# A change to a kernel

A Trainium2 kernel in raw Bass. Each change is traced through the code before it is run; then its result is given, and at the end why.

## The inputs

From the reference program:

~~~python
D_MODEL = 1024
BATCH = 1
SEQ = 256
DEPTH = 1
N_MEM = 256
D_MIX = D_MODEL
HEAD_DIM = 64
NSA_HEADS = 8
NSA_KV_HEADS = 2
NSA_WIDTH = NSA_HEADS * HEAD_DIM
NSA_KV_WIDTH = NSA_KV_HEADS * HEAD_DIM
CONV_WIDTH = D_MIX - NSA_WIDTH
CONV_K = 3
CMP_LEN = 32
CMP_STRIDE = 16
CMP_HIDDEN = 256
SEL_LEN = 64
N_SEL = 16
WINDOW = 512
Q_BLK = 128
ROPE_THETA = 10000.0
XATTN_HEADS = 4
XATTN_HEAD_DIM = D_MODEL // XATTN_HEADS
N_EXPERTS = 32
TOP_K = 4
D_FF = D_MODEL
SWIGLU_LIMIT = 7.0
SWIGLU_ALPHA = 1.702
MOE_BLK = 128
RMS_EPS = 1e-5
NEG_INF = -1e30
FORCED = 1e30
IN_SIZES = (NSA_WIDTH, NSA_KV_WIDTH, NSA_KV_WIDTH, NSA_KV_WIDTH, NSA_KV_WIDTH, NSA_KV_WIDTH, NSA_KV_WIDTH, 3 * NSA_HEADS, CONV_WIDTH, CONV_WIDTH, CONV_WIDTH)
IN_COLS = NSA_WIDTH + 6 * NSA_KV_WIDTH + 3 * NSA_HEADS + 3 * CONV_WIDTH
kernel_name = 'hymba_nsa_shortconv_moe_block'
~~~

The reference program's inputs, by name, type and shape:

~~~text
x: float32 [1, 256, 1024]
mem: float32 [1, 256, 1024]
positions: int32 [1, 256]
g_mix_norm: float32 [1, 1024]
w_mix_in: float32 [1, 1024, 2840]
cmp_pos_k: float32 [1, 32, 64]
cmp_pos_v: float32 [1, 32, 64]
cmp_w1_k: float32 [1, 2048, 256]
cmp_b1_k: float32 [1, 256]
cmp_w2_k: float32 [1, 256, 64]
cmp_w1_v: float32 [1, 2048, 256]
cmp_b1_v: float32 [1, 256]
cmp_w2_v: float32 [1, 256, 64]
conv_w: float32 [1, 3, 512]
g_nsa_out: float32 [1, 512]
g_conv_out: float32 [1, 512]
w_mix_out: float32 [1, 1024, 1024]
g_xattn_norm: float32 [1, 1024]
g_mem_norm: float32 [1, 1024]
w_xq: float32 [1, 1024, 1024]
w_xkv: float32 [1, 1024, 2048]
w_xo: float32 [1, 1024, 1024]
g_moe_norm: float32 [1, 1024]
w_router: float32 [1, 1024, 32]
b_router: float32 [1, 32]
w_gate_up: float32 [1, 32, 1024, 2048]
b_gate_up: float32 [1, 32, 2048]
w_down: float32 [1, 32, 1024, 1024]
b_down: float32 [1, 32, 1024]
g_final: float32 [1024]
~~~

## The kernel

This version passes the check below. Parts that the changes do not touch are left out, as marked.

~~~python
import math
import numpy as np
import concourse.bass as bass
from concourse import mybir
from contextlib import ExitStack
F32 = mybir.dt.float32
F32R = mybir.dt.float32r
BF16 = mybir.dt.bfloat16
I32 = mybir.dt.int32
ALU = mybir.AluOpType
ACT = mybir.ActivationFunctionType
AX = mybir.AxisListType.X
P = 128
BANK = 512
D = 1024
S = 256
T = S // P
KC = D // P
HD = 64
G, J = 2, 4
NSA = G * J * HD
ROWC = 1304
CONVW = 512
CC = CONVW // P
NCMP, CSTR, CLEN, CHID = 15, 16, 32, 256
MC = CLEN * HD // P
XH, XD = 4, 256
E = 32
# ... lines 29 to 32 left out
RING = 11
FILLS = 6
# ... lines 35 to 45 left out
    def link(ins, sem=None):
        sem = default if sem is None else sem
        key = id(sem)
        count[key] = count.get(key, 0) + 1
        ins.then_inc(sem, 1)
        eng.wait_ge(sem, count[key])
    return link
def trunk(nc, x, mem, positions, g_mix_norm, w_mix_in, cmp_pos_k, cmp_pos_v, cmp_w1_k, cmp_b1_k,
# ... lines 54 to 57 left out
    with ctx:
        def sb(name, shape, dt=F32):
            return ctx.enter_context(nc.sbuf_tensor(name, shape, dt))
        def sem(name):
            return ctx.enter_context(nc.semaphore(name))
# ... lines 63 to 70 left out
        R = sb("R", [P, 24576])
        XM = sb("XM", [P, 4096])
        MK = sb("MK", [P, 2048 + SMALL])
        convT = sb("convT", [P, CC, S])
        A = sb("A", [P, 8192])
        H = sb("H", [P, T, D])
        XMT = sb("XMT", [P, 4096])
        QK = sb("QK", [P, 4096])
# ... lines 79 to 81 left out
        XS = XM[:, 0:2048].rearrange("p (t n) -> p t n", t=T)
# ... lines 83 to 85 left out
        MV = mem_raw
        xtf, mtf = XMT[:, 0:2048], XMT[:, 2048:4096]
        XT = xtf.rearrange("p (k n) -> p k n", k=KC)
# ... lines 89 to 91 left out
        w_out = R[:, 0:8192].rearrange("p (k n) -> p k n", k=KC)
        w_xv = R[:, 0:8192].rearrange("p (k n) -> p k n", k=KC)
        w_o2 = R[:, 16384:24576].rearrange("p (h k n) -> p h k n", h=2, k=KC)
# ... lines 95 to 111 left out
        ident = sb("ident", [P, P])
        prm_rows = early_sb([R_END, P])
        prm = sb("prm", [P, R_END + KC])
        ones = sb("ones", [P, 1])
# ... lines 116 to 125 left out
        QA, KA = QK[:, 0:2048], QK[:, 2048:4096]
# ... lines 127 to 144 left out
        csm = early_sb([P, 16])
        gmx = early_sb([P, KC])
        w_rt = early_sb([P, KC, E])
# ... lines 148 to 150 left out
        x_lo = XMT_p[:, 0:2048].rearrange("p (k n) -> p k n", k=KC)
        m_hi = XMT_p[:, 2048:4096].rearrange("p (k n) -> p k n", k=KC)
# ... lines 153 to 158 stand in the diff
                return R, 10240 + kc * 3 * CONVW + (0, 2, 1)[q] * CONVW
            return (R if q < 5 else A), kc * D + ((q - 3) % 2) * BANK
        def raw(u):
            base, at = unit_raw(u)
            return base[:, at:at + BANK]
        def low(u):
# ... lines 165 to 170 stand in the diff
            i = u % 4 if u < UNITS_X else u % HIB
            return (R_p[:, 8192 + i * BANK:8192 + (i + 1) * BANK] if i < 4
# ... lines 173 to 179 stand in the diff
        u_sb = QA[:, 1024:2048].rearrange("p (t n) -> p t n", t=T)
        b_sb = xsf[:, 0:1024].rearrange("p (t n) -> p t n", t=T)
        conv_y = convT[:]
        sq = QA[:, 0:1024].rearrange("p (t c n) -> p t c n", t=T, c=4)
# ... lines 184 to 195 left out
        Pcf = tail[:, 3584:4096]
        Pc = Pcf.rearrange("p (a c) -> p a c", c=32)[:, :, 0:NCMP]
# ... lines 198 to 200 left out
        wo_lo = R_p[:, 0:8192].rearrange("p (k n) -> p k n", k=KC)
        wo_hi = R_p[:, 8192:16384].rearrange("p (k n) -> p k n", k=KC)
# ... lines 203 to 211 left out
        KV_AFTER = {0: 0, 2: 2, 4: 4, 6: 6}
# ... lines 213 to 225 stand in the diff
        b_prt = A[0:96, 4096:4096 + BW // 2].bitcast(BF16)
        gcl, ucl, sgm, hmf, orow = (A[:, 5632 + 512 * i:6144 + 512 * i] for i in range(5))
# ... lines 228 to 233 stand in the diff
        selT = cvf[:, 512:768]
# ... lines 235 to 267 left out
        def bank(i, n=1):
            return ps[:, i * BANK:(i + n) * BANK]
# ... lines 270 to 272 left out
        pe_unit, act_uhi, dve_ulo = sem("pe_unit"), sem("act_uhi"), sem("dve_ulo")
# ... lines 274 to 278 left out
        ld_c1, ld_out, ld_xv, ld_xk, ld_q2, ld_o2 = (sem("ld_c1"), sem("ld_out"), sem("ld_xv"),
# ... lines 280 to 286 left out
        pool_bias = sem("pool_bias")
# ... lines 288 to 292 left out
        act_rows = sem("act_rows")
# ... lines 294 to 300 stand in the diff
                                                           sem("dve_hx"), sem("act_hs"), sem("dve_hT"))
# ... lines 302 to 307 left out
        pe_pv, act_osq = sem("pe_pv"), sem("act_osq")
        pe_ss, act_sst, pe_mo, dve_h1 = sem("pe_ss"), sem("act_sst"), sem("pe_mo"), sem("dve_h1")
        pe_two, dve_two, act_two = sem("pe_two"), sem("dve_two"), sem("act_two")
        act_sp, dve_sp = sem("act_sp"), sem("dve_sp")
        act_rt, dve_rt = sem("act_rt"), sem("dve_rt")
        pe_s2, dve_m2, act_e2, dve_sum2 = sem("pe_s2"), sem("dve_m2"), sem("act_e2"), sem("dve_sum2")
        pe_xo, dve_h2 = sem("pe_xo"), sem("dve_h2")
        pe_lg, dve_ng, act_gx, dve_g, pe_cnt, dve_flg = (sem("pe_lg"), sem("dve_ng"), sem("act_gx"), sem("dve_g"),
                                                        sem("pe_cnt"), sem("dve_flg"))
        arrived = [sem(f"arrived{i}") for i in range(RING)]
        freed = sem("freed")
        m_selx, m_selg, m_bsel, m_gath, m_xg = sem("m_selx"), sem("m_selg"), sem("m_bsel"), sem("m_gath"), sem("m_xg")
        m_gcl, m_swi, m_sg, m_h = sem("m_gcl"), sem("m_swi"), sem("m_sg"), sem("m_h")
        m_tr, m_hT, m_sgT, m_sTc, m_bias, m_o = (sem("m_tr"), sem("m_hT"), sem("m_sgT"), sem("m_sTc"), sem("m_bias"),
                                                 sem("m_o"))
        m_y, m_xr, m_xT = sem("m_y"), sem("m_xr"), sem("m_xT")
# ... lines 324 to 335 left out
        CNV_GROUP = [(0, 2), (0, 2), (1, 3), (1, 3), (1, 3), (2, 3), (2, 3), (2, 3)]
# ... lines 337 to 347 stand in the diff
            if j < GU_FILLS:
                return FILLS * A_EXP + (k - A_EXP) * GU_FILLS + j
# ... lines 350 to 360 left out
        with nc.Block() as block:
            @block.sync
            def _(sp):
# ... lines 364 to 406 left out
                for n in range(2):
                    sp.dma_start(w_o2[:, n], chunked(w_xo[0, :, n * BANK:(n + 1) * BANK])).then_inc(ld_o2, 16)
                def fill(e, j, slot):
                    if j < GU_FILLS:
                        src = w_gate_up[0, e, j * 2 * P:(j + 1) * 2 * P, :].rearrange("o (p c) n -> p (o c n)", c=2)
                    else:
                        f = (j - GU_FILLS) * 4 * P
# ... lines 414 to 420 stand in the diff
                            with sp.Fori(0, ROUNDS - 1) as r:
                                on = sp.value_load(flg[0:1, bass.ds(r + 1, 1)], min_val=0, max_val=1)
                                with sp.If(on > 0):
                                    with sp.Fori(0, E) as e:
                                        for i in range(FILLS):
                                            sp.wait_ge(g_freed, r * (E * FILLS) + e * FILLS + i + 1)
                                            fill(bass.ds(e, 1), i, spare_slot(i)).then_inc(g_arr[i % SPARE], 16)
                            sp.wait_ge(g_done, 1)
                    if n == 2:
                        sp.wait_ge(pe_two, TWO["q", 1])
                        for i, src in enumerate((b_gate_up, b_down)):
# ... lines 432 to 446 stand in the diff
                    if n >= RING:
                        sp.wait_ge(freed, n - RING + 1)
                    if n == FILLS * E - 1:
                        f = (j - GU_FILLS) * 4 * P
                        halves = w_down[0, k:k + 1, f:f + 4 * P, :].rearrange("o (p h c) n -> p h (o c n)", h=2, c=2)
                        sp.dma_start(ring[ring_slot(k, j)][:, 0:2 * D], halves[:, 0]).then_inc(arrived[ring_slot(k, j)], 16)
                        sp.dma_start(ring[ring_slot(k, j)][:, 2 * D:4 * D], halves[:, 1]).then_inc(ld_last, 16)
# ... lines 454 to 463 left out
            def _(pool):
# ... lines 465 to 478 left out
                                        base=-(CLEN - 1), pattern=[[P, T]], channel_multiplier=1).then_inc(pool_cst, 1)
# ... lines 480 to 494 stand in the diff
                    pool.wait_ge(ld_bias[i], 16 * 3)
# ... lines 496 to 518 left out
            def _(act):
                link = links(act, act_seq)
                def root(t, src, junk):
                    link(nc.scalar.activation(junk, src, ACT.Square, accum_out=ss[:, t:t + 1]))
                    return nc.scalar.activation(rst[:, t:t + 1], ss[:, t:t + 1], ACT.Sqrt, bias=eps[:], scale=1.0 / D)
# ... lines 524 to 542 left out
                def unit_high(u):
                    q, kc = u // KC, u % KC
                    if q < 3:
                        act.wait_ge(ld_cnv[CNV_GROUP[kc][0]], 16 * CNV_GROUP[kc][1])
                    elif q < 5:
# ... lines 548 to 559 stand in the diff
# ... lines 560 to 739 left out
                def second(what, t, b, dst, scale=None):
                    act.wait_ge(pe_two, TWO[what, t])
                    nc.scalar.activation(dst, bank(b), ACT.Copy, scale=1.0 if scale is None else scale).then_inc(act_two, 1)
                def split_high(what, t, dst):
                    act.wait_ge(pe_two, TWO[what, t])
                    for h in range(2):
                        nc.scalar.copy(dst[:, 4 * h:4 * h + 4, :], bank(4 * t + h).rearrange("p (c n) -> p c n", c=4)).then_inc(act_sp, 1)
# ... lines 747 to 753 stand in the diff
                    return x[:, t, 4:8, :].rearrange("p c n -> p (c n)")
                for u in range(UNITS + 4, UNITS + 8):
                    unit_high(u)
                for t in range(T):
                    act.wait_ge(dve_h1, T + t + 1)
                    root(t, H[:, t, :], sq_junk[t]).then_inc(act_rt, 1)
# ... lines 760 to 764 left out
                second("q", 0, 3, XS[:, 0, BANK:D], rst[:, 0:1])
                second("qT", 0, 1, last_half(qT2, 0))
                act.wait_ge(dve_rt, 2)
                second("q", 1, 7, XS[:, 1, BANK:D], rst[:, 1:2])
                def exps2(t):
                    act.wait_ge(dve_m2, t + 1)
                    act.wait_ge(pe_two, TWO["qT", t])
                    for h in range(XH):
                        nc.scalar.activation(P2[:, t, h, :], bank(4 * t + 2, 2)[:, h * S:(h + 1) * S], ACT.Exp,
                                             bias=cnm[:, XH * t + h:XH * t + h + 1], scale=XD ** -0.5,
                                             accum_out=csm[:, XH * t + h:XH * t + h + 1]).then_inc(act_e2, 1)
                second("qT", 1, 5, last_half(qT2, 1))
                def pv_second(t):
                    act.wait_ge(pe_two, TWO["pv", t])
                    act.wait_ge(dve_sum2, t + 1)
                    for h in (2, 3):
                        ins = nc.scalar.activation(XS[:, t, h * XD:(h + 1) * XD], bank(4 * t + 3)[:, (h - 2) * XD:(h - 1) * XD],
# ... lines 782 to 799 stand in the diff
# ... lines 800 to 803 left out
                def expert(k):
                    act.wait_ge(m_gcl, k + 1)
                    nc.scalar.activation(sgm, gcl, ACT.Sigmoid, scale=ALPHA).then_inc(m_sg, 1)
                    if k + 1 < E:
                        act.wait_ge(m_gath, k + 2)
                        nc.scalar.copy(hmf, bank(X_BANK)).then_inc(m_xr, 1)
                    act.wait_ge(m_tr, k + 1)
# ... lines 811 to 817 stand in the diff
                with act.If(more > 0):
                    with act.Fori(0, ROUNDS - 1) as r:
                        on = act.value_load(flg[0:1, bass.ds(r + 1, 1)], min_val=0, max_val=1)
                        with act.If(on > 0):
                            with act.Fori(0, E) as e:
# ... lines 823 to 827 left out
# ... lines 828 to 833 stand in the diff
                nc.scalar.copy(hmf, bank(X_BANK)).then_inc(m_xr, 1)
                act.wait_ge(m_tr, A_EXP + 1)
# ... lines 836 to 851 left out
            def _(dve):
# ... lines 853 to 863 left out
                def row_low(kc, cols=range(3)):
                    base, part, at = ROW_AT[kc]
                    for n in cols:
                        w = min(BANK, ROWC - n * BANK)
                        dve.wait_ge(act_rhi, 3 * kc + n + 1)
                        V.tensor_tensor(part[:, at + n * BANK:at + n * BANK + w], base[:, at + n * BANK:at + n * BANK + w],
# ... lines 870 to 876 stand in the diff
                        V.tensor_tensor(low(u), raw(u), high(u), ALU.subtract).then_inc(dve_ulo, 1)
                x_low(0, (0,))
# ... lines 879 to 1024 left out
                    link(V.tensor_copy(vc[:], bank(7)[:, 256:256 + HD]), dve_ckv)
# ... lines 1026 to 1032 stand in the diff
                                "p (j c) -> p j c", j=J), HD ** -0.5,
                                cmask[:, t, :].unsqueeze(1).to_broadcast([P, J, NCMP]), ALU.mult, ALU.add))
                    link(V.tensor_reduce(cnm[:], Pc, AX, ALU.max))
                    link(V.tensor_tensor(Pc, Pc, cnm[:].unsqueeze(2).to_broadcast([P, 16, NCMP]), ALU.subtract), dve_cx)
                def cmp_weigh():
# ... lines 1038 to 1044 stand in the diff
                    link(V.tensor_tensor(Pc, Pc, csm[:].unsqueeze(2).to_broadcast([P, 16, NCMP]), ALU.mult), dve_cp)
# ... lines 1046 to 1134 left out
                for u in range(UNITS + 2, UNITS + 4):
                    unit_low(u)
                dve.wait_ge(act_sst, 2)
# ... lines 1138 to 1144 stand in the diff
                    dve.wait_ge(pe_two, TWO[what, t])
                    V.tensor_copy(dst, bank(b)).then_inc(dve_two, 1)
                def reciprocal_root(t, i):
                    dve.wait_ge(act_rt, T * i + t + 1)
                    link(V.reciprocal(rst[:, t:t + 1], rst[:, t:t + 1]), dve_rt)
                def first_half(x, t):
                    return x[:, t, 0:4, :].rearrange("p c n -> p (c n)")
                def split_low(what, t, high, low):
                    for h in range(2):
                        dve.wait_ge(act_sp, SPLIT[what, t] + h + 1)
                        V.tensor_tensor(low[:, 4 * h:4 * h + 4, :], bank(4 * t + h).rearrange("p (c n) -> p c n", c=4),
                                        high[:, 4 * h:4 * h + 4, :], ALU.subtract).then_inc(dve_sp, 1)
# ... lines 1157 to 1165 left out
                for t in range(T):
# ... lines 1167 to 1176 left out
                    for u in range(*((UNITS + 8, UNITS + 12), (UNITS + 14, UNITS + 16))[t]):
                        unit_low(u)
                q_rows(0)
                first("qT", 0, 0, first_half(qT2, 0))
                q_rows(1)
                first("qT", 1, 4, first_half(qT2, 1))
                max2(0)
                def pv_first(t):
                    dve.wait_ge(act_e2, XH * (t + 1))
                    c = slice(XH * t, XH * (t + 1))
                    link(V.reciprocal(csm[:, c], csm[:, c]), dve_sum2)
                    dve.wait_ge(pe_two, TWO["pv", t])
                    V.tensor_tensor(XS[:, t, 0:BANK].rearrange("p (h n) -> p h n", h=2),
                                    bank(4 * t + 2).rearrange("p (h n) -> p h n", h=2),
                                    csm[:, XH * t:XH * t + 2].unsqueeze(2).to_broadcast([P, 2, XD]), ALU.mult
# ... lines 1192 to 1204 stand in the diff
                    dve.wait_ge(pe_lg, t + 1)
# ... lines 1206 to 1212 left out
                    link(V.scalar_tensor_tensor(eq[:, t, :], cum[:, t, :], need[:, t:t + 1], eq[:, t, :], ALU.is_le, ALU.mult))
# ... lines 1214 to 1223 stand in the diff
                dve.wait_ge(pool_moe, 9)
# ... lines 1225 to 1268 left out
                def expert(k):
                    dve.wait_ge(freed, FILLS * k + GU_FILLS)
                    V.tensor_scalar(gcl, bank(G_BANK), LIM, None, ALU.min).then_inc(m_gcl, 1)
                    V.tensor_scalar(ucl, bank(U_BANK), LIM, -LIM, ALU.min, ALU.max).then_inc(m_swi, 1)
                    dve.wait_ge(m_gcl, k + 1)
                    dve.wait_ge(m_swi, 2 * k + 1)
                    V.scalar_tensor_tensor(ucl, ucl, 1.0, gcl, ALU.add, ALU.mult).then_inc(m_swi, 1)
                    dve.wait_ge(m_swi, 2 * k + 2)
                    dve.wait_ge(m_sg, k + 1)
                    V.tensor_tensor(ucl, ucl, sgm, ALU.mult).then_inc(m_h, 1)
                    if k + 1 < E:
                        dve.wait_ge(m_xT, k + 2)
                        xg_out(xgT).then_inc(m_xg, 1)
                    dve.wait_ge(m_sgT, k + 1)
                    V.tensor_copy(selT, bank(G_BANK)[:, 0:S]).then_inc(m_sTc, 1)
                    if k + 2 < E:
                        for ins in build_selx(selx, col(k + 2)):
                            ins.then_inc(m_selx, 1)
                    if k + 1 < E:
                        for ins in build_selg(selg, col(k + 1), col(k + 1)):
# ... lines 1289 to 1300 stand in the diff
                    with dve.Fori(0, ROUNDS - 1) as r:
                        on = dve.value_load(flg[0:1, bass.ds(r + 1, 1)], min_val=0, max_val=1)
                        with dve.If(on > 0):
                            with dve.Fori(0, E) as e:
# ... lines 1305 to 1318 left out
                                V.scalar_tensor_tensor(ucl, ucl, 1.0, gcl, ALU.add, ALU.mult).then_inc(g_swi, 1)
                                dve.wait_ge(g_swi, r * (2 * E) + e * 2 + 2)
                                dve.wait_ge(g_sg, r * (2 * E) + e * 2 + 2)
# ... lines 1322 to 1327 stand in the diff
                    dve.wait_ge(m_gcl, k + 1)
                    dve.wait_ge(m_swi, 2 * k + 1)
                    V.scalar_tensor_tensor(ucl, ucl, 1.0, gcl, ALU.add, ALU.mult).then_inc(m_swi, 1)
# ... lines 1331 to 1356 left out
            def _(pe):
                mm = nc.tensor.matmul
                def tr(dst, src):
                    k = src.shape[0]
                    return nc.tensor.transpose(dst, src, ident[0:k, 0:k])
# ... lines 1362 to 1373 left out
                def split_mm(o, hi, lo, whi, wlo, kc):
                    mm(o, hi, whi, start=(kc == 0), stop=False)
                    mm(o, lo, whi, start=False, stop=False)
                    return mm(o, hi, wlo, start=False, stop=(kc == KC - 1))
# ... lines 1378 to 1486 left out
                def p_transposes(n):
# ... lines 1488 to 1493 left out
                    for g in range(G):
                        for k in range(2):
                            for b in range(t + 1):
                                i = k * (t + 1) + b
# ... lines 1498 to 1514 stand in the diff
                    last.then_inc(pe_ss, 1)
# ... lines 1516 to 1547 left out
                def cmp_scores():
                    pe.wait_ge(dve_ckv, 2)
                    for t in range(T):
                        for j in range(J):
                            for g in range(G):
                                gp = slice(g * HD, (g + 1) * HD)
                                at = 384 + t * 60 + j * 15
                                last = mm(bank(3 + 4 * g)[:, at:at + 15], qT[gp, j, t * P:(t + 1) * P], kcT[gp, :], start=True, stop=True)
# ... lines 1556 to 1568 stand in the diff
# ... lines 1569 to 1614 left out
                for n in range(T * J):
# ... lines 1616 to 1639 left out
                    if n == 7:
# ... lines 1641 to 1647 stand in the diff
# ... lines 1648 to 1654 left out
# ... lines 1655 to 1661 stand in the diff
                pe.wait_ge(dve_tlo, CC + 2 * J)
# ... lines 1663 to 1665 left out
                def eight_transposes(what, t, src):
                    for c in range(KC):
                        last = tr(bank(4 * t + c // 4)[:, (c % 4) * P:(c % 4 + 1) * P], src[:, c * P:(c + 1) * P])
                    last.then_inc(pe_two, 1)
                def ready(what, t):
                    pe.wait_ge(dve_two, EVICT[what, t])
                    pe.wait_ge(act_two, EVICT[what, t])
                def query_rows(t, n):
                    for c in range(KC):
                        u = UNITS + n * KC + c
                        if c % 4 == 0:
                            pe.wait_ge(dve_sp, SPLIT["h1T", t] + c // 4 + 1)
                        if t == 0:
                            pe.wait_ge(dve_ulo, u + 1)
# ... lines 1680 to 1693 stand in the diff
# ... lines 1694 to 1696 left out
                query_rows(0, 1).then_inc(pe_two, 1)
# ... lines 1698 to 1720 left out
                def pv2(t):
# ... lines 1722 to 1726 left out
                    last.then_inc(pe_two, 1)
# ... lines 1728 to 1730 left out
# ... lines 1731 to 1759 stand in the diff
# ... lines 1760 to 1762 left out
                pe.wait_ge(dve_h2, 4)
                four_transposes(1, H[:, 1, :])
                router(0, range(4, KC)).then_inc(pe_lg, 1)
# ... lines 1766 to 1820 left out
                def scatter(t, selT=selT, orow=orow):
                    for s in range(2):
                        last = mm(bank(Y_BANK + 2 * t + s), selT[s * SLOTS:(s + 1) * SLOTS, t * P:(t + 1) * P],
                                  orow[s * SLOTS:(s + 1) * SLOTS, :], start=False, stop=False, skip_group_check=True)
                    return last
# ... lines 1826 to 1828 left out
# ... lines 1829 to 1834 stand in the diff
                        pe.wait_ge(m_sTc, k)
                    bias(G_BANK, 0, bsel)
                    pe.wait_ge(m_xg, k + 1)
                    bias(U_BANK, FF, bsel)
                    for j in range(GU_FILLS):
                        pe.wait_ge(arrived[ring_slot(k, j)], ring_at(k, j))
                        gate_up(j, xgT, ring[ring_slot(k, j)]).then_inc(freed, 1)
                    if k + 1 < E:
                        pe.wait_ge(m_selx, T * (k + 2))
                        gather(selx).then_inc(m_gath, 1)
# ... lines 1845 to 1856 stand in the diff
                        gather_transposes().then_inc(m_xT, 1)
                    pe.wait_ge(m_h, k + 1)
                    h_transposes().then_inc(m_tr, 1)
                    pe.wait_ge(m_selg, T * (k + 1))
                    sel_transposes(selg).then_inc(m_sgT, 1)
                    pe.wait_ge(m_hT, k + 1)
                    bias(O_BANK, 2 * FF, bsel).then_inc(m_bias, 1)
                    for i in range(FILLS - GU_FILLS):
# ... lines 1865 to 1876 stand in the diff
                        on = pe.value_load(flg[0:1, bass.ds(r + 1, 1)], min_val=0, max_val=1)
                        with pe.If(on > 0):
                            with pe.Fori(0, E) as e:
# ... lines 1880 to 1895 left out
                                for i in range(FILLS - GU_FILLS):
                                    j = GU_FILLS + i
                                    pe.wait_ge(g_arr[j % SPARE], r * (32 * E) + e * 32 + 16 * (j // SPARE + 1))
                                    down(i, ring[spare_slot(j)]).then_inc(g_freed, 1)
                                pe.wait_ge(g_o, r * E + e + 1)
                                pe.wait_ge(g_sTc, r * E + e + 1)
# ... lines 1902 to 1907 stand in the diff
# ... lines 1908 to 1910 left out
                    for j in range(GU_FILLS):
                        pe.wait_ge(arrived[ring_slot(k, j)], ring_at(k, j))
                        gate_up(j, xgT, ring[ring_slot(k, j)]).then_inc(freed, 1)
# ... lines 1914 to 1969 left out
~~~

## The check

Each version is built for the chip and then run in the instruction-level simulator with its race detector on. The run must end, and the outputs must be finite and agree with the reference within bounds. A version can fail by a data race, a semaphore race, a deadlock, NaN or inf, wrong values, a read of memory that it has not written, or a refusal by the build. The simulator fills memory that was never written with NaN and refuses most reads of bytes that still belong to an earlier tile. The race detector takes semaphore waits and drains, with what follows from them, as order. Queue order serves between TensorE's matmuls and transposes, except in the row-tile case below; on another engine it does not order a compute instruction's write after an earlier compute instruction's read, whatever the distance. It also counts as data races, when nothing orders them, two engines on one PSUM bank and 32-partition quadrant, reads included; two matmuls from different row tiles of one tiling mode into one bank and quadrant; and two Pool instructions in which different Q7 cores both read or both write the same 16 partitions, the cores being counted from each operand's start partition. A wait on an engine's compute instruction covers its earlier compute instructions. Most reads of SBUF or PSUM bytes last written under another tensor's name are refused, padding included.

## Change 1, to the kernel above

~~~diff
--- before.py
+++ after.py
@@ -153,6 +153,8 @@
         m_lo = MV_p.rearrange("p (k n) -> p k n", k=KC)
         def unit_raw(u):
             q, kc = u // KC, u % KC
+            if u >= UNITS_O:
+                return R, 16384 + (u - UNITS_O) * BANK
             if u >= UNITS:
                 return A, kc * D + (q - 7) * BANK
             if q < 3:
@@ -165,6 +167,8 @@
             base, at = unit_raw(u)
             return (R_p if base is R else A_p)[:, at:at + BANK]
         def high(u):
+            if u >= UNITS_O:
+                return QK_p[:, u % KC * BANK:(u % KC + 1) * BANK]
             if u >= UNITS:
                 at = (12288, 4096)[u // KC - 7] + u % KC * BANK
                 return R_p[:, at:at + BANK]
@@ -173,7 +177,7 @@
                     else XMT_p[:, (i - 4) * BANK:(i - 3) * BANK])
         def slot_free(u):
             return u - 3 if u < UNITS_X + 4 else max(u - HIB + 1, UNITS_X)
-        UNITS_X, UNITS_V, UNITS = 3 * KC, 5 * KC, 7 * KC
+        UNITS_X, UNITS_V, UNITS, UNITS_O = 3 * KC, 5 * KC, 7 * KC, 9 * KC
         UNIT_BANKS = [(3, 7), (2, 6), (1, 5), (3, 7), (2, 6), (2, 6), (2, 6)]
         cvw = convT[:].rearrange("p c n -> p (c n)")
         kraw = cvw[:, 0:768].rearrange("p (t k n) -> p t k n", t=T, k=3)
@@ -213,13 +217,14 @@
         assert U_FIRST + sum(U_AT.values()) == 4 * KC
         P2 = xsf.rearrange("p (t h n) -> p t h n", t=T, h=XH)
         qT2 = QA[:, :].rearrange("p (t c n) -> p t c n", t=T, c=KC)
-        oT2 = mtf.rearrange("p (t c n) -> p t c n", t=T, c=KC)
+        o_hi = XMT_p[:, 2048:4096].rearrange("p (t c n) -> p t c n", t=T, c=KC)
+        o_lo = XMT_p[:, 0:2048].rearrange("p (t c n) -> p t c n", t=T, c=KC)
         h_hi = XMT_p[:, 0:2048].rearrange("p (k n) -> p k n", k=KC)
         h_lo = XMT_p[:, 2048:4096].rearrange("p (k n) -> p k n", k=KC)
         sq_junk = [QK[:, 2048 + t * D:2048 + (t + 1) * D] for t in range(T)]
         P2T = xtf.rearrange("p (t h m n) -> p t h m n", t=T, h=XH, m=2)
         R_slot = [R[:, f * 4096:(f + 1) * 4096] for f in range(6)]
-        ring = [R_slot[0], R_slot[2], R_slot[1], R_slot[3], A[:, 0:4096], QK[:, :], XM[:, :], R_slot[4], R_slot[5], XMT[:, :],
+        ring = [R_slot[0], R_slot[2], R_slot[1], R_slot[3], A[:, 0:4096], XM[:, :], R_slot[4], QK[:, :], R_slot[5], XMT[:, :],
                 MK[:, MOE_KEEP:MOE_KEEP + 4096]]
         BW = 2 * FF + D
         b_raw = [A[0:96, 5632:5632 + 2 * FF], convT[0:96].rearrange("p c n -> p (c n)")]
@@ -228,6 +233,8 @@
         hTm = hmf.rearrange("p (c n) -> p c n", c=4)
         hT_b, selT_b, orow_b = sgm.rearrange("p (c n) -> p c n", c=4), gcl[:, 0:S], hmf
         junk = [A[:, 6144:7168], A[:, 6144:7168]]
+        h2T = A[:, 5632:7680].rearrange("p (k n) -> p k n", k=KC)
+        h2_junk = A[:, 7680:8192].bitcast(BF16)
         early_junk = convT[:].rearrange("p c n -> p (c n)")
         cvf = convT[:].rearrange("p c n -> p (c n)")
         xgT = cvf[:, 0:512].rearrange("p (m n) -> p m n", m=KC)
@@ -294,7 +301,7 @@
         dve_rem, act_trig = sem("dve_rem"), sem("act_trig")
         dve_cnv, dve_kT = sem("dve_cnv"), sem("dve_kT")
         act_cy = sem("act_cy")
-        act_whi, pool_wlo, act_thi, dve_tlo = sem("act_whi"), sem("pool_wlo"), sem("act_thi"), sem("dve_tlo")
+        act_whi, pool_mix, act_thi, dve_tlo = sem("act_whi"), sem("pool_mix"), sem("act_thi"), sem("dve_tlo")
         act_qkT = sem("act_qkT")
         pe_cT, dve_blk = sem("pe_cT"), sem("dve_blk")
         pe_hid, act_hid, dve_hx, act_hs, dve_hT = (sem("pe_hid"), sem("act_hid"),
@@ -337,11 +344,13 @@
         TWO = {x: n + 1 for n, x in enumerate([
             ("h1T", 0), ("h1T", 1), ("q", 0), ("qT", 0), ("q", 1), ("qT", 1), ("pT", 0), ("pv", 0),
             ("pT", 1), ("oT", 0), ("pv", 1), ("oT", 1), ("h2T", 0), ("h2T", 1), ("h2T", 2)])}
-        EVICT = {x: n + 1 for n, x in enumerate(x for x in TWO if x[0] != "h1T")}
-        SPLIT = {("h1T", 0): 0, ("h1T", 1): 2}
+        EVICT = {x: n + 1 for n, x in enumerate(x for x in TWO if x[0] not in ("h1T", "oT"))}
+        SPLIT = {("h1T", 0): 0, ("h1T", 1): 2, ("oT", 0): 4, ("oT", 1): 6}
         def chunked(w):
             return w.rearrange("(k p) n -> p k n", p=P)
         A_EXP, B_EXP = E - 2, E - 1
+        G_EXP = A_EXP - 2 * RING
+        assert G_EXP > 1
         def fill_no(k, j):
             if k < A_EXP:
                 return FILLS * k + j
@@ -414,7 +423,7 @@
                         src = w_down[0, e, f:f + 4 * P, :].rearrange("o (p c) n -> p (o c n)", c=4)
                     return sp.dma_start(ring[slot], src)
                 for n, (k, j) in enumerate(STREAM):
-                    if n == FILLS * A_EXP + 2:
+                    if n == FILLS * G_EXP + 2:
                         sp.wait_ge(dve_flg, 1)
                         more = sp.value_load(flg[0:1, 1:2], min_val=0, max_val=1)
                         with sp.If(more > 0):
@@ -432,15 +441,11 @@
                             for part in range(3):
                                 sp.dma_start(b_raw[i][part * E:(part + 1) * E, :], src[0]).then_inc(ld_bias[i], 16)
                     if n == 5:
-                        sp.wait_ge(pe_s2, T)
+                        sp.wait_ge(pe_two, TWO["oT", 1])
                     if n == 6:
-                        sp.wait_ge(pe_two, TWO["oT", 1])
+                        sp.wait_ge(pe_unit, UNITS + KC)
                     if n == 7:
                         sp.wait_ge(pe_xo, 3)
-                    if n == 8:
-                        sp.wait_ge(pe_xo, 4)
-                    if n == 9:
-                        sp.wait_ge(pe_lg, T)
                     if n == 10:
                         sp.wait_ge(pe_cnt, T + 1)
                         sp.wait_ge(m_bsel, 1)
@@ -480,15 +485,23 @@
                 def weight_low(i):
                     c = MIX_ORDER[i]
                     pool.wait_ge(act_whi, i + 1)
-                    nc.gpsimd.tensor_tensor(wo_lo[:, c, :], w_out[:, c, :], wo_hi[:, c, :], ALU.subtract).then_inc(pool_wlo, 1)
+                    nc.gpsimd.tensor_tensor(wo_lo[:, c, :], w_out[:, c, :], wo_hi[:, c, :], ALU.subtract).then_inc(pool_mix, 1)
                 pool.wait_ge(pe_unit, UNITS_X)
                 nc.gpsimd.memset(blkf, 0.0).then_inc(pool_cst, 1)
                 nc.gpsimd.memset(Pcf, 0.0).then_inc(pool_cst, 1)
+                def fold_squares(x):
+                    link(nc.gpsimd.tensor_tensor(x[:, :, 0:2, :], x[:, :, 0:2, :], x[:, :, 2:4, :], ALU.add))
+                    nc.gpsimd.tensor_tensor(x[:, :, 0, :], x[:, :, 0, :], x[:, :, 1, :], ALU.add).then_inc(pool_mix, 1)
+                pool.wait_ge(act_cy, CC + 1)
+                fold_squares(sq)
                 i = 0
                 for n in range(T * J):
                     for _ in MIX_AT.get(n, []):
                         weight_low(i)
                         i += 1
+                for t in range(T):
+                    pool.wait_ge(act_osq, t + 1)
+                    fold_squares(sq[:, t:t + 1])
                 def bias_parts(i):
                     raw = b_raw[i]
                     prt = b_prt[:, 2 * FF * i:2 * FF * i + raw.shape[1]]
@@ -548,12 +561,17 @@
                         act.wait_ge(ld_xv, 16)
                     elif q < 7:
                         act.wait_ge(ld_xk, 16)
-                    else:
+                    elif q < 9:
                         act.wait_ge(ld_q2, 16)
                         act.wait_ge(pe_mo, T)
+                    else:
+                        act.wait_ge(ld_o2, 32)
+                        act.wait_ge(pe_s2, T)
                     if 4 <= u < UNITS:
                         act.wait_ge(pe_unit, slot_free(u))
-                    if u >= UNITS:
+                    if u >= UNITS_O + KC:
+                        act.wait_ge(pe_unit, UNITS + kc + 1)
+                    if UNITS <= u < UNITS_O:
                         nc.scalar.activation(high(u), raw(u), ACT.Copy, scale=prm[:, R_XA + kc:R_XA + kc + 1]).then_inc(act_uhi, 1)
                     else:
                         nc.scalar.copy(high(u), raw(u)).then_inc(act_uhi, 1)
@@ -747,7 +765,7 @@
                 def second_gain(what, t, row):
                     act.wait_ge(pe_two, TWO[what, t])
                     for c in range(4, KC):
-                        ins = nc.scalar.activation(XT[:, c, t * P:(t + 1) * P], bank(4 * t + 1)[:, (c - 4) * P:(c - 3) * P],
+                        ins = nc.scalar.activation(h2T[:, c, t * P:(t + 1) * P], bank(4 * t + 1)[:, (c - 4) * P:(c - 3) * P],
                                                    ACT.Copy, scale=prm[:, row + c:row + c + 1])
                     ins.then_inc(act_two, 1)
                 def last_half(x, t):
@@ -782,18 +800,27 @@
                                                    ACT.Copy, scale=csm[:, XH * t + h:XH * t + h + 1])
                     ins.then_inc(act_two, 1)
                 exps2(0)
+                for u in range(UNITS_O, UNITS_O + 2):
+                    unit_high(u)
                 second("pT", 0, 1, P2T[:, 0, 2:4].rearrange("p h m n -> p (h m n)"))
+                for u in range(UNITS_O + 2, UNITS_O + 4):
+                    unit_high(u)
                 exps2(1)
                 pv_second(0)
                 second("pT", 1, 5, P2T[:, 1, 2:4].rearrange("p h m n -> p (h m n)"))
-                second("oT", 0, 1, last_half(oT2, 0))
+                split_high("oT", 0, o_hi[:, 0])
+                for u in range(UNITS_O + 4, UNITS_O + 6):
+                    unit_high(u)
                 pv_second(1)
-                second("oT", 1, 5, last_half(oT2, 1))
+                for u in range(UNITS_O + 6, UNITS_O + 8):
+                    unit_high(u)
+                split_high("oT", 1, o_hi[:, 1])
+                for u in range(UNITS_O + 8, UNITS_O + 16):
+                    unit_high(u)
                 act.wait_ge(pool_bias, 4)
                 for t in range(T):
-                    act.wait_ge(dve_h2, 2 * t + 2)
-                    act.wait_ge(pe_two, TWO["oT", t])
-                    root(t, H[:, t, :], junk[t]).then_inc(act_rt, 1)
+                    act.wait_ge(dve_h2, 3 + t)
+                    root(t, H[:, t, :], h2_junk).then_inc(act_rt, 1)
                     if t == 0:
                         second_gain("h2T", t, R_MOE)
                 for t in range(T):
@@ -811,7 +838,7 @@
                     nc.scalar.copy(hmf, bank(O_BANK)).then_inc(m_hT, 1)
                     act.wait_ge(freed, FILLS * (k + 1))
                     nc.scalar.copy(orow, bank(O_BANK)).then_inc(m_o, 1)
-                for k in range(A_EXP):
+                for k in range(G_EXP):
                     expert(k)
                 act.wait_ge(dve_flg, 1)
                 more = act.value_load(flg[0:1, 1:2], min_val=0, max_val=1)
@@ -828,6 +855,8 @@
                                 nc.scalar.copy(hmf, bank(O_BANK)).then_inc(g_hT, 1)
                                 act.wait_ge(g_freed, r * (E * FILLS) + e * FILLS + FILLS + SPARE)
                                 nc.scalar.copy(orow, bank(O_BANK)).then_inc(g_o, 1)
+                for k in range(G_EXP, A_EXP):
+                    expert(k)
                 act.wait_ge(m_gcl, A_EXP + 1)
                 nc.scalar.activation(sgm, gcl, ACT.Sigmoid, scale=ALPHA).then_inc(m_sg, 1)
                 act.wait_ge(m_gath, B_EXP + 1)
@@ -870,7 +899,7 @@
                                         row_hi[kc % ROWB][:, n * BANK:n * BANK + w], ALU.subtract).then_inc(dve_rlo, 1)
                 def unit_low(u):
                     dve.wait_ge(act_uhi, u + 1)
-                    if u >= UNITS:
+                    if UNITS <= u < UNITS_O:
                         V.scalar_tensor_tensor(low(u), raw(u), prm[:, R_XA + u % KC:R_XA + u % KC + 1], high(u),
                                                ALU.mult, ALU.subtract).then_inc(dve_ulo, 1)
                     else:
@@ -1026,7 +1055,7 @@
                 def cmp_scores():
                     dve.wait_ge(pe_hid, 4)
                     dve.wait_ge(pool_cst, 7)
-                    pc4 = Pc.rearrange("p (g t j) c -> p g t j c", g=G, t=T)
+                    pc4 = Pc.rearrange("p (j g t) c -> p g t j c", g=G, t=T)
                     for g in range(G):
                         for t in range(T):
                             link(V.scalar_tensor_tensor(pc4[:, g, t], bank(3 + 4 * g)[:, 384 + t * 60:444 + t * 60].rearrange(
@@ -1038,7 +1067,7 @@
                     dve.wait_ge(act_ce, 1)
                     link(V.tensor_reduce(csm[:], Pc, AX, ALU.add))
                     link(V.reciprocal(csm[:], csm[:]))
-                    c4 = csm[:].rearrange("p (g t j) -> p g t j", g=G, t=T)
+                    c4 = csm[:].rearrange("p (j g t) -> p g t j", g=G, t=T)
                     for t in range(T):
                         gt0 = gates[:, t, :].rearrange("p (g j b) -> p g j b", g=G, j=J)[:, :, :, 0]
                         link(V.scalar_tensor_tensor(c4[:, :, t, :], c4[:, :, t, :], valid[:, t:t + 1], gt0, ALU.mult, ALU.mult))
@@ -1138,7 +1167,7 @@
                 link(V.reciprocal(gsr[:, 2:4], gsr[:, 2:4]))
                 def gain_rows(what, t, row, n):
                     dve.wait_ge(pe_two, TWO[what, t + n])
-                    V.tensor_tensor(XT[:, 4 * n:4 * n + 4, t * P:(t + 1) * P], bank(4 * t + n).rearrange("p (c n) -> p c n", c=4),
+                    V.tensor_tensor(h2T[:, 4 * n:4 * n + 4, t * P:(t + 1) * P], bank(4 * t + n).rearrange("p (c n) -> p c n", c=4),
                                     prm[:, row + 4 * n:row + 4 * n + 4].unsqueeze(2).to_broadcast([P, 4, P]), ALU.mult
                                     ).then_inc(dve_two, 1)
                 def first(what, t, b, dst):
@@ -1192,13 +1221,23 @@
                                     ).then_inc(dve_two, 1)
                 first("pT", 0, 0, P2T[:, 0, 0:2].rearrange("p h m n -> p (h m n)"))
                 max2(1)
+                for u in range(UNITS_O, UNITS_O + 3):
+                    unit_low(u)
                 pv_first(0)
                 first("pT", 1, 4, P2T[:, 1, 0:2].rearrange("p h m n -> p (h m n)"))
-                first("oT", 0, 0, first_half(oT2, 0))
+                unit_low(UNITS_O + 3)
+                split_low("oT", 0, o_hi[:, 0], o_lo[:, 0])
                 pv_first(1)
-                first("oT", 1, 4, first_half(oT2, 1))
+                for u in range(UNITS_O + 4, UNITS_O + 6):
+                    unit_low(u)
+                split_low("oT", 1, o_hi[:, 1], o_lo[:, 1])
+                for u in range(UNITS_O + 6, UNITS_O + 8):
+                    unit_low(u)
                 def token_rows(t, n):
-                    dve.wait_ge(pe_xo, 2 * t + n + 1)
+                    if (t, n) == (1, 0):
+                        dve.wait_ge(pe_unit, UNITS + KC)
+                    else:
+                        dve.wait_ge(pe_xo, 1 + t + n)
                     hn = H[:, t, n * BANK:(n + 1) * BANK]
                     link(V.tensor_tensor(hn, hn, bank(4 * t + 2 + n), ALU.add), dve_h2)
                 def top_four(t):
@@ -1214,10 +1253,13 @@
                     link(V.tensor_tensor(gt[:, t, :], gt[:, t, :], eq[:, t, :], ALU.add), dve_g)
                     link(V.tensor_scalar(gneg[:, t:t + 1], top[:, t, 0:1], -1.0, None, ALU.mult), dve_ng)
                 token_rows(0, 0)
+                for u in range(UNITS_O + 8, UNITS_O + 16):
+                    unit_low(u)
+                token_rows(1, 0)
                 token_rows(0, 1)
+                dve.wait_ge(pool_bias, 4)
                 gain_rows("h2T", 0, R_MOE, 0)
                 reciprocal_root(0, 1)
-                token_rows(1, 0)
                 gain_rows("h2T", 1, R_MOE, 0)
                 token_rows(1, 1)
                 gain_rows("h2T", 1, R_MOE, 1)
@@ -1289,12 +1331,12 @@
                             ins.then_inc(m_selg, 1)
                         dve.wait_ge(m_bias, k + 1)
                         V.tensor_scalar(bsel, bdiff, float(k + 1), None, ALU.is_equal).then_inc(m_bsel, 1)
-                for k in range(A_EXP):
+                for k in range(G_EXP):
                     expert(k)
                 more = dve.value_load(flg[0:1, 1:2], min_val=0, max_val=1)
                 with dve.If(more > 0):
-                    dve.wait_ge(freed, FILLS * A_EXP)
-                    dve.wait_ge(m_y, A_EXP)
+                    dve.wait_ge(freed, FILLS * G_EXP)
+                    dve.wait_ge(m_y, G_EXP)
                     for i in range(SPARE):
                         V.memset(token[:, i:i + 1], 0.0).then_inc(g_freed, 1)
                     V.memset(token[:, SPARE:SPARE + 1], 0.0).then_inc(g_y, 1)
@@ -1322,6 +1364,8 @@
                                 V.tensor_tensor(ucl, ucl, sgm, ALU.mult).then_inc(g_h, 1)
                                 dve.wait_ge(g_tr, r * E + e + 1)
                                 V.tensor_copy(selT, bank(G_BANK)[:, 0:S]).then_inc(g_sTc, 1)
+                for k in range(G_EXP, A_EXP):
+                    expert(k)
                 def swiglu(k):
                     V.tensor_scalar(gcl, bank(G_BANK), LIM, None, ALU.min).then_inc(m_gcl, 1)
                     V.tensor_scalar(ucl, bank(U_BANK), LIM, -LIM, ALU.min, ALU.max).then_inc(m_swi, 1)
@@ -1498,17 +1542,15 @@
                                 last = tr(bank(4 + g)[:, i * P:(i + 1) * P], Pb[:, n % 2, g, k, b * P:(b + 1) * P])
                     last.then_inc(pe_pt, 1)
                 def column_sums(dst, t):
-                    for c in range(4):
-                        last = mm(dst, sq[:, t, c, :], ones[:, 0:1], start=(c == 0), stop=(c == 3))
-                    return last
+                    return mm(dst, sq[:, t, 0, :], ones[:, 0:1], start=True, stop=True)
                 def conv_sums():
                     pe.wait_ge(pool_cst, 5)
-                    pe.wait_ge(act_cy, CC + 1)
+                    pe.wait_ge(pool_mix, 1)
                     for t in range(T):
                         last = column_sums(bank(3)[:, t:t + 1], t)
                     last.then_inc(pe_ss, 1)
                 def o_sums():
-                    pe.wait_ge(act_osq, T)
+                    pe.wait_ge(pool_mix, 1 + 8 + T)
                     pe.wait_ge(act_pt, 2 * T * J)
                     for t in range(T):
                         last = column_sums(bank(2)[:, t:t + 1], t)
@@ -1556,13 +1598,8 @@
                     last.then_inc(pe_hid, 1)
                 def cmp_p_transposes():
                     pe.wait_ge(dve_cp, 1)
-                    for g in range(G):
-                        for t in range(T):
-                            q = 32 * (2 * g + t)
-                            for j in range(J):
-                                a = (g * T + t) * J + j
-                                last = mm(bank(3)[q:q + 32, j * P:(j + 1) * P], Pcf[:, a * 32:(a + 1) * 32], ident[:],
-                                          start=True, stop=True)
+                    for j in range(J):
+                        last = tr(bank(3)[:, j * P:(j + 1) * P], Pcf[:, j * P:(j + 1) * P])
                     last.then_inc(pe_hid, 1)
                 def pv(t):
                     pe.wait_ge(act_pt, 2 * J * (t + 1))
@@ -1641,7 +1678,7 @@
                         key_transposes((0, 1))
                         pe.wait_ge(dve_tlo, CC)
                         pe.wait_ge(act_osq, 1)
-                        pe.wait_ge(pool_wlo, 4)
+                        pe.wait_ge(pool_mix, 1 + 4)
                         mix_out(0, 1, (1,))
                         key_transposes((2, 3))
                         pe.wait_ge(dve_sm, T * J)
@@ -1655,7 +1692,7 @@
                 pe.wait_ge(act_sst, 1)
                 pv(1)
                 pe.wait_ge(dve_tlo, CC + J)
-                pe.wait_ge(pool_wlo, 8)
+                pe.wait_ge(pool_mix, 1 + 8)
                 pe.wait_ge(dve_h1, T)
                 mix_out(0, 0).then_inc(pe_mo, 1)
                 o_sums()
@@ -1680,14 +1717,17 @@
                         last = split_mm(bank(4 * t + 2 + n), h_hi[:, c, t * P:(t + 1) * P], h_lo[:, c, t * P:(t + 1) * P],
                                         high(u), low(u), c)
                     return last
-                def half_rows(t, n, lhs, w, chunks=range(KC)):
+                def half_rows(t, n, chunks=range(KC)):
                     for c in chunks:
-                        last = mm(bank(4 * t + 2 + n), lhs(c), w(c, n), start=(c == 0), stop=(c == KC - 1))
+                        u = UNITS_O + n * KC + c
+                        if c % 4 == 0:
+                            pe.wait_ge(dve_sp, SPLIT["oT", t] + c // 4 + 1)
+                        if t == 0:
+                            pe.wait_ge(dve_ulo, u + 1)
+                        last = split_mm(bank(4 * t + 2 + n), o_hi[:, t, c, :], o_lo[:, t, c, :], high(u), low(u), c)
+                        if (t, n) == (1, 0):
+                            last.then_inc(pe_unit, 1)
                     return last
-                def wo(c, n):
-                    return w_o2[:, n, c, :]
-                def ot(t):
-                    return lambda c: oT2[:, t, c, :]
                 pe.wait_ge(dve_h1, T + 1)
                 eight_transposes("h1T", 0, H[:, 0, :])
                 mix_out(1, 0, (1,)).then_inc(pe_mo, 1)
@@ -1731,29 +1771,26 @@
                 ready("pv", 0)
                 eight_transposes("oT", 0, XS[:, 0, :])
                 pv2(1)
-                pe.wait_ge(ld_o2, 32)
-                ready("oT", 0)
-                half_rows(0, 0, ot(0), wo).then_inc(pe_xo, 1)
+                half_rows(0, 0, range(4))
                 ready("pv", 1)
                 eight_transposes("oT", 1, XS[:, 1, :])
-                half_rows(0, 1, ot(0), wo).then_inc(pe_xo, 1)
-                ready("oT", 1)
-                half_rows(1, 0, ot(1), wo).then_inc(pe_xo, 1)
-                pe.wait_ge(dve_h2, 2)
-                eight_transposes("h2T", 0, H[:, 0, :])
+                half_rows(0, 0, range(4, KC)).then_inc(pe_xo, 1)
+                half_rows(1, 0)
+                half_rows(0, 1).then_inc(pe_xo, 1)
                 def router(t, chunks):
                     for kc in chunks:
-                        last = mm(bank(4 * t + 2)[:, 0:E], XT[:, kc, t * P:(t + 1) * P], w_rt[:, kc, :],
+                        last = mm(bank(4 * t + 2)[:, 0:E], h2T[:, kc, t * P:(t + 1) * P], w_rt[:, kc, :],
                                   start=(kc == 0), stop=(kc == KC - 1))
                     return last
                 def four_transposes(n, src):
                     for c in range(4 * n, 4 * n + 4):
                         last = tr(bank(4 + n)[:, (c % 4) * P:(c % 4 + 1) * P], src[:, c * P:(c + 1) * P])
                     last.then_inc(pe_two, 1)
-                half_rows(1, 1, ot(1), wo, range(4))
+                half_rows(1, 1, range(4))
                 pe.wait_ge(dve_h2, 3)
+                eight_transposes("h2T", 0, H[:, 0, :])
                 four_transposes(0, H[:, 1, :])
-                half_rows(1, 1, ot(1), wo, range(4, KC)).then_inc(pe_xo, 1)
+                half_rows(1, 1, range(4, KC)).then_inc(pe_xo, 1)
                 ready("h2T", 0)
                 router(0, range(4))
                 def y_start(t):
@@ -1829,6 +1866,11 @@
                 pe.wait_ge(m_xr, 1)
                 gather_transposes().then_inc(m_xT, 1)
                 pe.wait_ge(pool_bias, 4)
+                def scatter_rows(k):
+                    pe.wait_ge(m_o, k)
+                    pe.wait_ge(m_sTc, k)
+                    scatter(0)
+                    scatter(1).then_inc(m_y, 1)
                 def expert(k):
                     pe.wait_ge(m_bsel, k + 1)
                     if k >= 1:
@@ -1845,12 +1887,8 @@
                     if k == 0:
                         y_start(1)
                         pe.wait_ge(dve_flg, 1)
-                    else:
-                        pe.wait_ge(m_o, k)
-                    if k >= 1:
-                        pe.wait_ge(m_sTc, k)
-                        scatter(0)
-                        scatter(1).then_inc(m_y, 1)
+                    elif k != G_EXP:
+                        scatter_rows(k)
                     if k + 1 < E:
                         pe.wait_ge(m_xr, k + 2)
                         pe.wait_ge(m_swi, 2 * k + 1)
@@ -1865,12 +1903,9 @@
                         j = GU_FILLS + i
                         pe.wait_ge(arrived[ring_slot(k, j)], ring_at(k, j))
                         down(i, ring[ring_slot(k, j)]).then_inc(freed, 1)
-                for k in range(A_EXP):
+                for k in range(G_EXP):
                     expert(k)
-                pe.wait_ge(m_o, A_EXP)
-                pe.wait_ge(m_sTc, A_EXP)
-                scatter(0)
-                scatter(1).then_inc(m_y, 1)
+                scatter_rows(G_EXP)
                 more = pe.value_load(flg[0:1, 1:2], min_val=0, max_val=1)
                 with pe.If(more > 0):
                     with pe.Fori(0, ROUNDS - 1) as r:
@@ -1902,6 +1937,9 @@
                                 scatter(0)
                                 scatter(1).then_inc(g_y, 1)
                     mm(bank(G_BANK)[:, 0:P], ident[:], ident[:], start=True, stop=True).then_inc(g_done, 1)
+                for k in range(G_EXP, A_EXP):
+                    expert(k)
+                scatter_rows(A_EXP)
                 def gate_up_all(k):
                     pe.wait_ge(m_bsel, k + 1)
                     pe.wait_ge(m_sTc, k)
~~~

### Trace

1. The diff, in order.
- `unit_raw`, `high`, `UNITS_O = 72`: units 72..87 read `R[16384 + (u-72)*512]`; `high` goes to `QK_p[(u%8)*512]`.
- `oT2` is replaced by `o_hi` (XMT_p 2048:4096) and `o_lo` (XMT_p 0:2048).
- `ring`: slots 5, 6, 7 become XM, R_slot[4], QK. New `h2T` (A 5632:7680) and `h2_junk` (A 7680:8192, bf16).
- `pool_wlo` becomes `pool_mix`; EVICT drops "oT"; SPLIT gains 4 and 6; `G_EXP = 30 - 22 = 8`.
- SP: the spare-round block moves to fill 50; waits for n = 5, 6 change, those for n = 8, 9 go.
- Pool: `fold_squares` on `sq`.
- ACT: new `unit_high` calls, `split_high("oT")`, root waits, expert loop split.
- DVE: `Pc`/`csm` order (j g t), `gain_rows` to `h2T`, `unit_low`, `split_low`, `token_rows` order.
- PE: `column_sums`, `cmp_p_transposes`, split `half_rows`, router on `h2T`, `scatter_rows`.

2. Addresses of the w_xo units. `w_o2[:, h, k, :]` sits at 16384 + h*4096 + k*512, and u = 72 + n*8 + c gives the same offset. `high(72..79)` covers QK 0:4096, which held `qT2` and, in its upper half, keys and `sq_junk`. `act.wait_ge(pe_s2, T)` puts these writes after both score groups. `ld_o2 >= 32` counts both DMAs.

3. Reuse of the QK slots. `pe_unit` stands at 56 after the early units, on the constants shown; `half_rows(1, 0)` raises it to 57..64, one per chunk. Unit 80 (kc 0) waits `pe_unit >= 57`, unit 87 waits 64. Tile 0's reads of the slot precede tile 1's on TensorE, and DVE's read of `high(72+kc)` is covered through `dve_ulo`. The overwrite is ordered.

4. Counts. `act_sp` and `dve_sp`: 4 after "h1T", 5, 6 for oT0, 7, 8 for oT1; `SPLIT + h + 1` gives 5, 6, 7, 8. `pe_xo`: (0,0)=1, (0,1)=2, (1,1)=3; `1 + t + n` gives 1, 2, 3. `dve_h2`: (0,0)=1, (1,0)=2, (0,1)=3, (1,1)=4, so `3 + t` means tile t is complete. `pool_mix`: 1 for the first fold, 2..9 for the weights, 10 and 11 for the folds; waits 1, 5, 9, 11 agree.

5. A cycle of waits? PE `half_rows(0,0,range(4))` needs `dve_sp` 5 and `dve_ulo` 73..76; DVE issues units 72..75 and `split_low(oT,0)` needing only oT0, already issued. ACT's `pv_second(1)`, and units 78, 79 behind it, need `pv2(1)`, issued earlier. `half_rows(0,0,range(4,8))` needs `dve_ulo` 80: DVE passes `split_low(oT,1)`, which needs the oT1 transposes issued just before. Units 80..87 follow `pe_unit` 57..64, and `half_rows(0,1)` follows them. Every wait is met.

6. `o_lo` lies over `P2T` (XMT 0:2048): `o_lo[:,0]` over `P2T[:,0]`, read by `pv2(0)`, which precedes the oT0 transposes that `act_sp` derives from; tile 1 likewise. `o_hi` lies where `oT2` did.

7. PSUM banks for tile 0. The oT0 transposes write banks 0, 1; ACT reads them, DVE reads each after `act_sp`. `half_rows(0,0)` writes bank 2 after `ready("pv", 0)`. The h2T0 transposes follow `dve_sp` 6, waited in `half_rows`. `four_transposes(0)` into bank 4 follows `dve_sp` 8. `token_rows(1,0)` reads bank 6 after `pe_unit` 64. All ordered.

8. Ring fills. n=5 into XM waits the oT1 transposes, the last reader of XS. n=6 into R 16384:20480 waits `pe_unit` 64, the last reader of `low(72..79)`. n=7 into QK waits `pe_xo` 3, which now is `half_rows(1,1)`, the last reader of QK, of R 20480:24576 (n=8) and of XMT (n=9). SP waits in program order, so the removed waits are covered; the router now reads `h2T` in A.

9. `h2T` overlaps `b_raw[0]` (A 5632 onward, 2*FF wide). Both ACT and DVE wait `pool_bias >= 4` before writing it, and ACT before `h2_junk`. The later writes to `gcl`, `ucl`, `sgm`, `hmf` follow the router by the gating chain; those lines are left out.

10. Is `h2_junk` written twice without order? Before, `junk[0]` and `junk[1]` were also one region. `root` does `link(activation(junk, ...))`, so ACT waits for its own write before going on. The shape is 512 fp32 = 1024 bf16 = D. ACT's read of `H[:,t]` follows `dve_h2`. The removed `pe_two` "oT" wait is implied by `split_high`.

11. `rst` reuse: `root(0)` writes `rst[:,0]` after `dve_h2` 3, far past its earlier readers; unchanged in kind and covered by the `pe_two` waits.

12. Pool folds. `link` is used in `fold_squares`; the pool body's head is left out, so its definition there cannot be confirmed. Operands start at partition 0 over 128 partitions, so each Q7 core keeps its 16. The second add reads what the first wrote, behind `link`. The later folds touch disjoint `t`. Operands are SBUF fp32 with at most three free dims, legal for GpSimd.

13. The refill of `sq`. Formerly the conv squares were read only by `conv_sums` on PE; ACT's later write of o-squares followed that through `pe_ss` or later PE waits. Pool's accesses precede `conv_sums` by `pool_mix >= 1`, so any order after `conv_sums` covers them. For the second use, `o_sums` waits `pool_mix` 11, and later writers of QA follow it on PE chains. `pool.wait_ge(pe_unit, UNITS_X)` then `act_cy` could delay `weight_low`, but `act_whi` does not depend on Pool in the printed lines.

14. `cmp_p_transposes`. Old: block a=(g*T+t)*J+j, 32 wide, lands transposed at partitions 32*(2g+t), columns j*128. New: index a = j*4 + g*2 + t, so `Pcf[:, j*128:(j+1)*128]` holds (g,t) at 32*(2g+t); one 128×128 transpose gives the same layout. Padding columns are zeroed by the Pool memset. `pc4` and `c4` both use (j g t); `cnm` is uniform over the 16 rows. Any other reader of `csm` in the old order would be in left-out lines.

15. The moved spare rounds. SP enters at n=50, after issuing fills 48, 49 of expert 8, mirroring the old offset of 2. `fill_no(8,0)=48`, slot 4; old `fill_no(30,0)=180`, slot 4; the difference 132 = 12*11, so `spare_slot` keeps its relation. With 256 tokens, 4 picks and 32 experts, `more` may well be 1. Inside, DVE waits `freed >= 48` and `m_y >= 8`; PE's `scatter_rows(8)` gives 8, and `expert(8)` skips its scatter. Prefetched state: `expert(7)` leaves `xgT`, `selx`, `selg`, `bsel` for later experts, as `expert(29)` did; the loop bodies that must spare them are mostly left out. After the loop, DVE `expert(8)` waits `freed >= 52`, PE `bias(G_BANK)` follows its own closing matmul. ACT's later writes to `hmf`, `sgm` follow `m_gath`, `m_gcl`. `expert(8)` on PE gathers expert 9 from `selx` built before the loop, as the old tail did for expert 31.

16. Weighing. No printed line gives a certain fault. The riskiest new access is ACT's overwrite of `QK_p` by units 80..87, closed by `act.wait_ge(pe_unit, UNITS + kc + 1)`; next is fill 7 into QK, closed by `pe_xo >= 3`. Residual risk lies in left-out lines around the spare rounds and the pool's `link`. The forecast is a pass.

Verdict before the run: it passes the check (chance of passing: 66 in 100).

### Result

The version passed the check. It also gave the right result on a Trainium2 chip.

## Why change 1 passed

A near version read memory that it had not written, or went out of bounds:

~~~text
RuntimeError: Attempt to read data for sbuf tensor R_p (id: 6) accessed memory that's potentially conflicting with
  - R (line 60, 
~~~

From that version to this one (the hunks that bear on the fault; 10 others are left out):

~~~diff
--- before.py
+++ after.py
@@ -903,6 +903,4 @@
                         V.scalar_tensor_tensor(low(u), raw(u), prm[:, R_XA + u % KC:R_XA + u % KC + 1], high(u),
                                                ALU.mult, ALU.subtract).then_inc(dve_ulo, 1)
-                    elif u >= UNITS_O:
-                        V.tensor_tensor(low(u), low(u).bitcast(F32), high(u), ALU.subtract).then_inc(dve_ulo, 1)
                     else:
                         V.tensor_tensor(low(u), raw(u), high(u), ALU.subtract).then_inc(dve_ulo, 1)
~~~

The most fragile place is DVE's read of the loaded w_xo weights in units 72..87. SP writes them under the name `R`: `w_o2 = R[:, 16384:24576]`. `low(u)` addresses the same offsets under `R_p`, whose definition is left out.

The deciding rule comes from the check's description and the message: most reads of bytes last written under another tensor's name are refused.

In this version `if UNITS <= u < UNITS_O:` sends these units to `V.tensor_tensor(low(u), raw(u), high(u), ALU.subtract)`. That line reads under `R` and writes under `R_p`. TensorE reads `low(u)` only after `pe.wait_ge(dve_ulo, u + 1)`, when `R_p` is the last writer. Units below `UNITS` ran the same line in the earlier kernel, protected by the same `raw(u)`.

The near version had `V.tensor_tensor(low(u), low(u).bitcast(F32), high(u), ALU.subtract)` for `u >= UNITS_O`. It read `R_p` before any write under that name had followed the load under `R`; the units below 24 had written part of that range under `R_p`, but before the load. The message names this pair, `R_p` against `R`, but no instruction, so unit 72 at offset 16384 is the likely first refusal. The near version on a chip: not run.

The trace in hindsight. The forecast was right. Steps 3, 4, 5 and 8 carried it: `pe_unit` 57..64, the semaphore counts and the ring fills all recount correctly.

The trace never tested under which name `unit_low` reads the loaded weights; step 2 checked offsets and waits, not names, so the risk that the near version met was left unexamined.

Left-out lines underlie step 3 (`pe_unit` at 56), step 8 (fill-to-slot mapping), steps 9, 11, 13, step 12 (Pool's `link`) and step 15 (`GU_FILLS`, loop bodies). "`more` may well be 1" was a guess. The pass settles Pool's `link` and the counts. It does not show whether the moved spare rounds executed.

To carry over. When new data is routed through a helper that has two named views of one SBUF region, such as `raw(u)` and `low(u)`, check that each read uses the name under which the DMA wrote until the bytes are written under the other name, and that the other name is read only after such a write.
